# A change to a kernel

A Trainium2 kernel in raw Bass. Each change is traced through the code before it is run; then its result is given, and at the end why.

## The inputs

From the reference program:

~~~python
D_MODEL = 1024
BATCH = 1
SEQ = 512
DEPTH = 1
DEC_BATCH = 1
DEC_SEQ = 1024
PAST_LEN = 128
N_MEM = 256
GRID_W = 64
HEAD_DIM = 64
D_MIX = D_MODEL
D_SGU = D_MIX // 2
SGU_HEADS = D_SGU // HEAD_DIM
D_NA = D_MIX - D_SGU
NA_HEADS = D_NA // HEAD_DIM
D_IN = 2 * D_SGU + 3 * D_NA
CHUNK = 128
NA_KH_MAX = 8
NA_KW = 16
NA_QCOLS = 16
NA_KCOLS = 2 * NA_KW
N_COL_BLOCKS = GRID_W // NA_QCOLS
XA_HEADS = 4
XA_HEAD_DIM = 128
D_XA = XA_HEADS * XA_HEAD_DIM
N_GROUPS = 4
EXPERTS_PER_GROUP = 8
N_EXPERTS = N_GROUPS * EXPERTS_PER_GROUP
TOP_K_IN_GROUP = 2
D_EXPERT = 128
EPS = 1e-6
kernel_name = 'hymba_gmlp_natten_hmoe_encoder'
_drawn_inputs = setup_inputs
def setup_inputs(seed: int = 0) -> dict:
    key = jax.random.key(seed)
    ks = jax.random.split(key, 32)
    nrm = lambda k, shape, s: jax.random.normal(k, shape, jnp.float32) * s
    gain = lambda k, shape: 1.0 + 0.02 * jax.random.normal(k, shape, jnp.float32)
    L = DEPTH
    return {
        'x_prompt': nrm(ks[0], (BATCH, SEQ, D_MODEL), 1.0),
        'x_sample': nrm(ks[1], (DEC_BATCH, DEC_SEQ, D_MODEL), 1.0),
        'mem_prompt': nrm(ks[2], (BATCH, N_MEM, D_MODEL), 1.0),
        'mem_sample': nrm(ks[3], (DEC_BATCH, N_MEM, D_MODEL), 1.0),
        'g_mix': gain(ks[4], (L, D_MODEL)),
        'w_in': nrm(ks[5], (L, D_MODEL, D_IN), D_MODEL ** -0.5),
        'g_sgu_v': gain(ks[6], (L, D_SGU)),
        'sgu_w': nrm(ks[7], (L, SGU_HEADS, CHUNK, CHUNK), CHUNK ** -0.5),
        'sgu_b': 1.0 + nrm(ks[8], (L, SGU_HEADS, CHUNK), 0.02),
        'na_rpb': nrm(ks[9], (L, NA_HEADS, 2 * NA_KH_MAX - 1, 2 * NA_KW - 1), 0.1),
        'g_out_a': gain(ks[10], (L, D_SGU)),
        'g_out_b': gain(ks[11], (L, D_NA)),
        'w_out': nrm(ks[12], (L, D_MIX, D_MODEL), D_MIX ** -0.5),
        'g_xattn': gain(ks[13], (L, D_MODEL)),
        'g_mem': gain(ks[14], (L, D_MODEL)),
        'w_xq': nrm(ks[15], (L, D_MODEL, D_XA), D_MODEL ** -0.5),
        'w_xkv': nrm(ks[16], (L, D_MODEL, 2 * D_XA), D_MODEL ** -0.5),
        'w_xo': nrm(ks[17], (L, D_XA, D_MODEL), D_XA ** -0.5),
        'g_moe': gain(ks[18], (L, D_MODEL)),
        'w_router_group': nrm(ks[19], (L, D_MODEL, N_GROUPS), D_MODEL ** -0.5),
        'w_router_expert': nrm(ks[20], (L, D_MODEL, N_EXPERTS), D_MODEL ** -0.5),
        'w_exp_gate': nrm(ks[21], (L, N_EXPERTS, D_MODEL, D_EXPERT), D_MODEL ** -0.5),
        'w_exp_up': nrm(ks[22], (L, N_EXPERTS, D_MODEL, D_EXPERT), D_MODEL ** -0.5),
        'w_exp_down': nrm(ks[23], (L, N_EXPERTS, D_EXPERT, D_MODEL), D_EXPERT ** -0.5),
        'g_final': gain(ks[24], (D_MODEL,)),
    }
def setup_inputs(seed=0):
    import zlib
    import numpy as np
    out = dict(_drawn_inputs(seed))
    spreads = {}
    factors = {'g_sgu_v': 3.302,
     'sgu_b': 3.382,
     'g_out_a': 2.897,
     'g_out_b': 2.825,
     'g_xattn': 8.0,
     'g_mem': 5.429,
     'g_final': 8.114,
     'g_moe': 8.0}
    for name, (base, spread) in spreads.items():
        noise = np.random.default_rng([zlib.crc32(name.encode()), seed]).standard_normal(out[name].shape)
        drawn = base * np.exp(spread * noise) if base else spread * noise
        out[name] = __import__('jax').numpy.asarray(drawn.astype(out[name].dtype))
    for name, factor in factors.items():
        out[name] = (out[name] * factor).astype(out[name].dtype)
    return out
~~~

## The kernel

This version passes the check below. Parts that the changes do not touch are left out, as marked.

~~~python
import concourse.bass as bass
from concourse import mybir
from contextlib import ExitStack
F32 = mybir.dt.float32
F32R = mybir.dt.float32r
I32 = mybir.dt.int32
ALU = mybir.AluOpType
ACT = mybir.ActivationFunctionType
AX = mybir.AxisListType.X
P = 128
D = 1024
KT = D // P
SEQ_P, SEQ_S = 512, 1024
T = SEQ_P + SEQ_S
NT = T // P
CH = 512
NCH = T // CH
N_MEM = 256
HALF = 512
NH = 8
HD = 64
NPAIR = NH // 2
GW = 64
KC = 32
QC = 16
QROWS = 4
GTOK = QROWS * GW
NKG = T // GTOK
KREL = 12
XH = 4
NG, EPG = 4, 8
# ... lines 32 to 45 left out
def hymba_encoder(nc, a, y_prompt, y_sample):
    ctx = ExitStack()
    with ctx:
        def sem(name):
            return ctx.enter_context(nc.semaphore(name))
        def pair(name):
            return [sem(f"{name}_{j}") for j in range(2)]
        used = [0]
        def at(kb, *shape, dt=F32):
            used[0] += 1
            base = nc.sbuf_base + (-nc.sbuf_base) % 32
            return nc.alloc_sbuf_tensor_at(f"at_{kb}_{used[0]}".replace(".", "_"), [P, *shape], dt, offset=base + int(kb * 1024))[:]
# ... lines 58 to 60 left out
        y_mix = dram("y_mix", [T, 2 * HALF])
# ... lines 62 to 86 left out
        sq_junk = at(186, HALF)
        x_junk0, x_junk = at(168, D), at(188, D)
        sgu_nat = at(188, NH, P)
        sgu_wT = at(194, NH, P)
        gv_row = at(198, HALF)
        na_bias = at(96, NPAIR, 3, KREL, KC)
        na_bias_row = at(114, NPAIR, 3, KREL, KC)
        w_qk = [at(132 + 4 * j, KT, P) for j in range(2)]
        w_qk_hi = [at(kb, KT, P, dt=F32R) for kb in (140, 194)]
        w_qk_lo = [at(132 + 4 * j, KT, P, dt=F32R) for j in range(2)]
        xT_hi = [at(16 * n, KT, CH, dt=F32R) for n in range(NCH)]
# ... lines 98 to 100 left out
        qk = at(144, NH, T)
        vals = at(0, NKG * 4, HALF)
        q_diag = [at(132 + 2 * j, 4, 2, QC, QROWS) for j in range(2)]
        na_o = [at(136 + j, 4, HD) for j in range(2)]
        na_p = [at(138 + 3 * j, 2, KREL * KC) for j in range(2)]
# ... lines 106 to 124 stand in the diff
        w_xo_hi = at(176, XH, D, dt=F32R)
        w_xo_lo = at(144, XH, D, dt=F32R)
# ... lines 127 to 135 stand in the diff
        gate = at(205, 2, NT)
        slot = at(205.25, 2, NT, dt=I32)
        slot_src = at(205.5, NBLK, dt=I32)
# ... lines 139 to 153 left out
        first_g = at(193.6875, NG)
        first_e = at(193.75, EPG)
        token = [at(193.8125, NT), at(193.9375, NT)]
        before = at(184.25, P)
# ... lines 158 to 178 left out
        w_in_here = [sem(f"w_in_here_{n}") for n in range(3)]
        w_v_here = sem("w_v_here")
        consts_here = sem("consts_here")
        sgu_w_here = sem("sgu_w_here")
        x_here = pair("x_here")
        w_qk_here = pair("w_qk_here")
        pad_here, bias_here = sem("pad_here"), sem("bias_here")
        vals_here = pair("vals_here")
        v_stored, ya_stored = pair("v_stored"), pair("ya_stored")
        na_stored = pair("na_stored")
        const_made, ident_made, fill_made, bias_neg = (sem(n) for n in ("const_made", "ident_made", "fill_made", "bias_neg"))
        x_sq, x_eps, x_rs, xs_ready, xt_done = (pair(n) for n in ("x_sq", "x_eps", "x_rs", "xs_ready", "xt_done"))
        xf_evac = sem("xf_evac")
        sgu_t, sgu_evac = sem("sgu_t"), sem("sgu_evac")
        v_done, u_done, v_gelu, u_gelu, v_sq, v_eps, v_rs, vn_ready, mix_done, mix_bias, ya_mul, ya_sq, ya_eps, ya_rs, yan_ready = (
            sem(n) for n in ("v_done", "u_done", "v_gelu", "u_gelu", "v_sq", "v_eps", "v_rs", "vn_ready", "mix_done",
                             "mix_bias", "ya_mul", "ya_sq", "ya_eps", "ya_rs", "yan_ready"))
        att_done, att_copied = sem("att_done"), sem("att_copied")
        chunk0_done, qk_done, qk_evac_v, qk_evac_s = sem("chunk0_done"), pair("qk_done"), pair("qk_evac_v"), pair("qk_evac_s")
        hi_made, lo_made = sem("hi_made"), sem("lo_made")
        zeroed, diag_ready, s_done, s_biased, p_exp, s_rcp = (
# ... lines 200 to 206 stand in the diff
        mem_here = pair("mem_here")
        n_sq, n_eps, n_rs, n_ready, nt_done, nt_evac = (sem(n) for n in ("n_sq", "n_eps", "n_rs", "n_ready", "nt_done", "nt_evac"))
        xn_stored = pair("xn_stored")
        mm_done, mm_evac = sem("mm_done"), sem("mm_evac")
        sx_done, sx_max, sx_neg, px_exp, sx_rcp, px_ready, ptx_done, ptx_evac = (
            sem(n) for n in ("sx_done", "sx_max", "sx_neg", "px_exp", "sx_rcp", "px_ready", "ptx_done", "ptx_evac"))
        route, route_exp, exp_done, chosen, route_const, count_done, slot_ready = (
            sem(n) for n in ("route", "route_exp", "exp_done", "chosen", "route_const", "count_done", "slot_ready"))
        slots_done, table_ready = (
            sem(n) for n in ("slots_done", "table_ready"))
        w_e_here = [sem(f"w_e_here_{n}") for n in range(RING)]
        xg_here = [sem(f"xg_here_{n}") for n in range(RING)]
        xgt_done, xg_hi, xg_lo, gu_done, e_silu, e_act, act_turned, act_evac, y_done, y_evac_s, y_evac_v = (
            sem(n) for n in ("xgt_done", "xg_hi", "xg_lo", "gu_done", "e_silu", "e_act", "act_turned", "act_evac",
                             "y_done", "y_evac_s", "y_evac_v"))
        y_sent = pair("y_sent")
        f_add, f_out = sem("f_add"), sem("f_out")
        yg_here, out_sent = [sem(f"yg_here_{n}") for n in range(AHEAD)], sem("out_sent")
        TPC = CH // P
# ... lines 226 to 310 left out
        def overflow_blocks(eng, body):
            used = eng.value_load(over_n[0:1, 0:1], min_val=0, max_val=NOVER)
            with eng.Fori(0, NOVER // RING) as i:
# ... lines 314 to 316 left out
        NSTEP = 2 * NKG
        def is_first(i, j):
            return isinstance(i, int) and i == 0 and j == 0
        W_UVV_PLACE = {1: 1, 0: 3, 2: 4}
        def split_x(t):
            return 2 if isinstance(t, int) and t == 0 else 4 + t
        def split_xT(n):
            return 4 + NT + (0 if n == 0 else n + 1)
        def split_w_qk(i, j):
# ... lines 326 to 335 stand in the diff
        def split_expert_at(e, h):
            return SPLIT_W_XO + 1 + XH * NCH + 2 * e + h
        def make_hi(act, place, hi, x):
            nc.scalar.activation(hi, x, ACT.Copy).then_inc(hi_made, 1)
        def make_lo(dve, place, lo, x, hi):
            dve.wait_ge(hi_made, place + 1)
            nc.vector.tensor_tensor(lo, x, hi.bitcast(F32), ALU.subtract).then_inc(lo_made, 1)
# ... lines 343 to 348 left out
        def first_then_loop(eng, n, body):
            body(0)
            with eng.Fori(1, n) as i:
                body(i)
# ... lines 353 to 369 left out
        def _(sp):
# ... lines 371 to 373 left out
            sp.dma_start(w_uvv[1][:, 0:KT // 2], w_in[:, 0:KT // 2, HALF:2 * HALF]).then_inc(w_v_here, 16)
            sp.dma_start(w_uvv[1][:, KT // 2:], w_in[:, KT // 2:, HALF:2 * HALF]).then_inc(w_in_here[1], 16)
# ... lines 376 to 383 left out
            sp.dma_start(w_uvv[0], w_in[:, :, 0:HALF]).then_inc(w_in_here[0], 16)
            sp.dma_start(w_uvv[2], w_in[:, :, 4 * HALF:5 * HALF]).then_inc(w_in_here[2], 16)
            rpb = a["na_rpb"][0]
            sp.wait_ge(fill_made, 1)
            sp.dma_start(pad_t[0:NH * 15, 39:55], rpb.rearrange("h r c -> (h r) c")[:, 7:23]).then_inc(pad_here, 16)
            sp.wait_ge(pad_here, 16)
            sp.dma_start(rpb_pad, pad_t[0:NH * 15, :]).then_inc(pad_here, 16)
# ... lines 391 to 407 left out
            def channel_tiles(i):
                for j in range(2):
                    sp.wait_ge(qk_done[j], i)
                    sp.dma_start(w_qk[j], w_in[:, :, bass.ds(2 * HALF + (2 * i + j) * P, P)]).then_inc(w_qk_here[j], 16)
# ... lines 412 to 436 left out
            sp.wait_ge(chunk0_done, NH)
            load_vals(0, 0, 2)
            for j in range(2):
                sp.wait_ge(qk_done[j], NH // 2)
            load_vals(1, 2, 4)
            def store_group(hp, g):
                sp.wait_ge(o_evac, 4 * (NKG * hp + g + 1))
                for half in range(2):
                    dst = y_mix[g * GTOK:(g + 1) * GTOK, bass.ds(HALF + (2 * hp + half) * HD, HD)]
                    sp.dma_start(dst.rearrange("(n q) d -> q n d", n=4),
                                 na_o[g % 2][half * HD:(half + 1) * HD]).then_inc(na_stored[g % 2], 16)
            def head_pair(hp):
                for g in range(NKG):
                    store_group(hp, g)
            def load_w_out(part):
                n, k = part // KT, part % KT
                sp.dma_start(w_out[n][:, k], a["w_out"][0][k * P:(k + 1) * P, n * HALF:(n + 1) * HALF]).then_inc(w_out_here, 16)
            for g in range(NKG):
                store_group(0, g)
                for part in range(3 * g, min(3 * g + 3, 2 * KT)):
# ... lines 457 to 495 stand in the diff
                sp.dma_start(w_gu[n][:, 1], a["w_exp_up"][0, one].rearrange("e (k p) f -> p (e k) f", p=P)).then_inc(w_e_here[n], 16)
            def load_down(e, n):
# ... lines 498 to 504 stand in the diff
            for n in range(first_moe, len(norms)):
                t = norms[n][1]
                sp.wait_ge(n_ready, n + 1)
                sp.dma_start(xn_moe[t * P:(t + 1) * P], hs[n % 2]).then_inc(xn_stored[n % 2], 16)
                if t == TPC - 1:
                    sp.wait_ge(mm_done, n_groups["q", NCH - 1, XH - 1] + 1)
# ... lines 511 to 538 left out
            for t in range(NT):
# ... lines 540 to 543 left out
                g, base = t // 2, 0 if t < SEQ_P // P else SEQ_P // GTOK
# ... lines 545 to 552 left out
        def _(pool):
# ... lines 554 to 586 left out
            pool.wait_ge(bias_here, 16 * 3 * QC)
# ... lines 588 to 595 left out
            for j in range(2):
                pool.wait_ge(qk_done[j], NH // 2)
# ... lines 598 to 600 left out
            for j in range(2):
                pool.wait_ge(qk_evac_v[j], 2 * (NH // 2))
                pool.wait_ge(qk_evac_s[j], NH // 2)
            def head_pair(hp):
                for g in range(NKG):
                    pool.wait_ge(s_done, 2 * (NSTEP * hp + max(2 * g - 2, 0)))
                    for half in range(2):
                        rows = slice(half * HD, (half + 1) * HD)
                        q = qk[rows, hp, g * GTOK:(g + 1) * GTOK].rearrange("p (r n c) -> p n c r", n=4, c=QC)
                        pool.tensor_copy(q_diag[g % 2][rows, :, half], q).then_inc(diag_ready, 1)
            first_then_loop(pool, NPAIR, head_pair)
# ... lines 612 to 617 stand in the diff
            for dst, pattern, base, cm in ((iota_e, [[P, NE]], 0, 0), (iota_b, [[1, NOVER]], 0, 0),
                                           (iota_j, [[P, NT - 1]], P, 0), (first_g, [[-1, NG]], NG, 0),
                                           (first_e, [[-1, EPG]], EPG, 0), (token[0], [[P, NT]], -2 * T, 1), (token[1], [[P, NT]], -T, 1)):
                pool.iota(dst, pattern=pattern, base=base, channel_multiplier=cm,
# ... lines 622 to 626 left out
            pool.affine_select(out=before, in_=before, compare_op=ALU.is_gt, fill=0.0, base=0,
                               pattern=[[1, P]], channel_multiplier=-1).then_inc(route_const, 1)
            for dst, pattern in ((iota_p, [[1, P]]), (iota_blk, [[P, NBLK]])):
                pool.iota(dst, pattern=pattern, base=0, channel_multiplier=0, allow_small_or_imprecise_dtypes=True).then_inc(route_const, 1)
# ... lines 631 to 664 left out
        def _(act):
            def square_x(i, j):
# ... lines 667 to 671 left out
                nc.scalar.activation(x_junk0 if first else x_junk, x_in[j], ACT.Square,
                                     scale=D ** -0.5, accum_out=ms[:, j:j + 1]).then_inc(x_sq[j], 1)
# ... lines 674 to 692 left out
            def tile_work(i, j, last):
# ... lines 694 to 713 left out
                act.dma_start(v_att[bass.ds(t * P, P)], v_st[j]).then_inc(v_stored[j], 16)
# ... lines 715 to 733 left out
            def channel_tiles(i, last=False):
                for j in range(2):
                    act.wait_ge(qk_done[j], i + 1)
                    nc.scalar.activation(qk[:, 2 * i + j, CH:2 * CH], bank[3 * j + 1][:], ACT.Copy).then_inc(qk_evac_s[j], 1)
# ... lines 738 to 740 left out
            with act.Fori(1, NH // 2 - 1) as i:
                channel_tiles(i)
            channel_tiles(NH // 2 - 1, True)
            def head_pair(hp):
                base = NSTEP * hp
                def exps(s):
                    width = len(NA_GROUPS[s // 2][0]) * P
                    for n in range(2):
                        act.wait_ge(s_biased, 2 * (base + s) + n + 1)
                        p = na_p[s % 2][:, n, 0:width]
                        nc.scalar.activation(p, p, ACT.Exp, bias=na_st[:, 2 * (s % 2) + n:2 * (s % 2) + n + 1], scale=-1.0,
                                             accum_out=na_st[:, 4 + 2 * (s % 2) + n:5 + 2 * (s % 2) + n]).then_inc(p_exp, 1)
                def evac_pT(s):
                    width = len(NA_GROUPS[s // 2][0]) * P
                    act.wait_ge(pt_done, base + s + 1)
                    act.wait_ge(o_done, base + s - 1 if s >= 1 else base)
                    nc.scalar.activation(na_pT[s % 2][:, 0, 0:width], bank[4][:, 0:width], ACT.Copy).then_inc(pt_evac_s, 1)
                for s in range(NSTEP + 1):
                    if s < NSTEP:
# ... lines 760 to 766 stand in the diff
                nc.scalar.activation(yb_junk, y_cat[j][:, HALF:], ACT.Square, scale=HALF ** -0.5,
                                     accum_out=ms[:, j:j + 1]).then_inc(x_sq[j], 1)
            def split_y_tile(i, j):
# ... lines 770 to 784 stand in the diff
                if not last:
                    split_y_tile(*((i, 1) if j == 0 else (i + 1, 0)))
            out_tiles(act, out_tile)
            def source(n):
                kind, t = norms[n]
                return mem_in[n] if kind == "mem" else H[:, t]
# ... lines 791 to 799 left out
            for what, n in order:
                if what == "sq":
# ... lines 802 to 807 left out
                    nc.scalar.activation(hs[n % 2], source(n), ACT.Square, scale=D ** -0.5,
                                         accum_out=ms[:, 4 + n % 2:5 + n % 2]).then_inc(n_sq, 1)
                elif what == "mm" and groups[n][0] == "o":
                    c, h = groups[n][1:]
                    act.wait_ge(mm_done, n + 1)
# ... lines 813 to 819 stand in the diff
                        act.wait_ge(ptx_done, n - 3)
                    for h in range(2):
                        k = 2 * (n % 4) + h
# ... lines 823 to 825 left out
                elif what == "PT":
                    c, t, hp = n // 8, (n % 8) // 2, n % 2
                    act.wait_ge(ptx_done, n + 1)
                    if n % 8 == 0 and c > 0:
                        act.wait_ge(mm_done, n_groups["o", c - 1, XH - 1] + 1)
                    nc.scalar.activation(pT_x[:, 2 * hp:2 * hp + 2, :, t * P:(t + 1) * P],
                                         bank[2 + n % 2][:].rearrange("p (h m t) -> p h m t", h=2, m=2), ACT.Copy).then_inc(ptx_evac, 1)
            act.wait_ge(route_exp, 1)
            nc.scalar.activation(rs8[1][:, :, 0:NG], rs8[0][:, :, 0:NG], ACT.Exp).then_inc(exp_done, 1)
# ... lines 835 to 858 left out
            def evac_y(b, j, half):
                act.wait_ge(y_done, b + 1)
                act.wait_ge(y_sent[j], 16 * half)
                nc.scalar.activation(y_st[j][:, 0:HALF], bank[5][:], ACT.Copy).then_inc(y_evac_s, 1)
# ... lines 863 to 890 left out
        def _(dve):
# ... lines 892 to 923 left out
            def tile_work(i, j, last):
# ... lines 925 to 938 left out
                nc.vector.tensor_tensor(mixed.rearrange("p (h d) -> p h d", h=NH), bank[5][:].rearrange("p (h d) -> p h d", h=NH),
                                        sgu_b.unsqueeze(2).to_broadcast([P, NH, HD]), ALU.add).then_inc(mix_bias, 1)
# ... lines 941 to 954 left out
            def channel_tiles(i, last=False):
                for j in range(2):
                    dve.wait_ge(qk_done[j], i + 1)
                    for n in (0, 2):
                        nc.vector.tensor_copy(qk[:, 2 * i + j, n * CH:(n + 1) * CH], bank[3 * j + n][:]).then_inc(qk_evac_v[j], 1)
# ... lines 960 to 965 left out
            dve.wait_ge(bias_here, 16 * 3 * QC + 16 * 2 * NH * QROWS)
            def head_pair(hp):
                base = NSTEP * hp
                def scores(s):
                    keys, first, row_masked = NA_GROUPS[s // 2]
                    width = len(keys) * P
                    kind = s % 2
                    bias = (na_bias_row if row_masked else na_bias)[:, hp, kind:kind + 2, first:first + width // KC].rearrange("p n r c -> p n (r c)")
                    for n in range(2):
                        dve.wait_ge(s_done, 2 * (base + s) + n + 1)
                        if n == 0:
                            dve.wait_ge(pt_done, base + s - 1 if s >= 1 else base)
                        k = 2 * (s % 2) + n
                        nc.vector.tensor_tensor_reduce(na_p[s % 2][:, n, 0:width], bank[k][:, 0:width], bias[:, n], -NA_SCALE, 3.0e38,
                                                       ALU.add, ALU.min, accum_out=na_st[:, k:k + 1]).then_inc(s_biased, 1)
                def evac_pT(s):
                    width = len(NA_GROUPS[s // 2][0]) * P
                    dve.wait_ge(p_exp, 2 * (base + s + 1))
                    dve.wait_ge(o_evac, 2 * (base + s - 1) if s >= 1 else 2 * base)
                    nc.vector.reciprocal(na_st[:, 8 + 2 * (s % 2):10 + 2 * (s % 2)], na_st[:, 4 + 2 * (s % 2):6 + 2 * (s % 2)]).then_inc(s_rcp, 1)
                    dve.wait_ge(pt_done, base + s + 1)
                    dve.wait_ge(o_done, base + s - 1 if s >= 1 else base)
                    nc.vector.tensor_copy(na_pT[s % 2][:, 1, 0:width], bank[5][:, 0:width]).then_inc(pt_evac_v, 1)
                def evac_o(s):
                    g = s // 2
                    dve.wait_ge(o_done, base + s + 1)
                    dve.wait_ge(s_rcp, base + s + 1)
                    if s % 2 == 0:
                        dve.wait_ge(na_stored[g % 2], 32 * (3 * hp + g // 2))
                    for half in range(2):
                        rows = slice(half * HD, (half + 1) * HD)
                        o = bank[6 + s % 2][rows, 0:2 * P].rearrange("p (n d) -> p n d", n=2)[:, :, half * HD:(half + 1) * HD]
                        r = na_st[rows, 8 + 2 * (s % 2):10 + 2 * (s % 2)].unsqueeze(2).to_broadcast([HD, 2, HD])
                        nc.vector.tensor_tensor(na_o[g % 2][rows, 2 * (s % 2):2 * (s % 2) + 2], o, r, ALU.mult).then_inc(o_evac, 1)
# ... lines 1000 to 1011 stand in the diff
            def gain_evac(dst, n, gain, done, first_bank=0):
                g = gain[:, 4 * n:4 * n + 4].unsqueeze(2).to_broadcast([P, 4, P])
                nc.vector.tensor_tensor(dst, bank[first_bank + n][:].rearrange("p (k t) -> p k t", k=4), g, ALU.mult).then_inc(done, 1)
            def evac_yT(i, j):
                dve.wait_ge(yt_done[j], i + 1)
                if not is_first(i, j):
                    dve.wait_ge(wo_done, 2 * i + j - 1)
                for n in range(2):
# ... lines 1020 to 1031 stand in the diff
                    evac_yT(*nxt)
                    split_y_tile(*nxt)
                if not last_pair:
                    scale_y(i + 1, j)
# ... lines 1036 to 1038 left out
                for n in range(2):
                    cols = slice(n * HALF, (n + 1) * HALF)
                    nc.vector.tensor_tensor(H[:, t, cols], bank[2 + 2 * j + n][:], x_res[j][:, cols], ALU.add).then_inc(h_added[j], 1)
            out_tiles(dve, add_rows)
            for what, n in order:
                if what == "pre":
# ... lines 1045 to 1047 left out
                    if kind == "moe":
                        dve.wait_ge(consts_here, 16 * 8)
                        nc.vector.scalar_tensor_tensor(hs[n % 2], H[:, t], r, gm_row, ALU.mult, ALU.mult).then_inc(n_ready, 1)
                    else:
                        nc.vector.tensor_scalar(hs[n % 2], mem_in[n] if kind == "mem" else H[:, t], r, None, ALU.mult).then_inc(n_ready, 1)
                elif what == "T":
# ... lines 1054 to 1057 left out
                    elif kind == "h":
                        if t % TPC == 0 and t > 0:
                            dve.wait_ge(mm_done, n_groups["q", t // TPC - 1, XH - 1] + 1)
# ... lines 1061 to 1069 left out
                elif what == "mm":
# ... lines 1071 to 1081 left out
                    elif kind == "route":
                        nc.vector.tensor_copy(logit[:, which[0]], b[:, 0:NG + NE]).then_inc(mm_evac, 1)
# ... lines 1084 to 1249 left out
        def _(pe):
# ... lines 1251 to 1295 left out
            def channel_tiles(i):
                for j in range(2):
                    pe.wait_ge(lo_made, split_w_qk(i, j) + 1)
                    pe.wait_ge(qk_evac_v[j], 2 * i)
                    pe.wait_ge(qk_evac_s[j], i)
                    for n in range(NCH):
                        c = slice(n * CH, (n + 1) * CH)
                        if is_first(i, j):
                            pe.wait_ge(lo_made, split_xT(n) + 1)
# ... lines 1305 to 1310 left out
            for j in range(2):
                pe.wait_ge(qk_evac_v[j], NH)
                pe.wait_ge(qk_evac_s[j], NH // 2)
            def head_pair(hp):
                base = NSTEP * hp
                def scores(s):
                    g = s // 2
                    keys = NA_GROUPS[g][0]
                    if s % 2 == 0:
                        pe.wait_ge(diag_ready, 2 * (NKG * hp + g + 1))
                    pe.wait_ge(s_biased, 2 * (base + s) - 2 if s >= 1 else 2 * base)
                    for n in range(2):
                        block = 2 * (s % 2) + n
                        q = q_diag[g % 2][:, block].rearrange("p h c r -> p (h c r)")
                        row0 = keys[0] * QROWS
                        k = qk[:, NPAIR + hp].rearrange("p (r c) -> p r c", c=GW)
                        k = k[:, row0:row0 + QROWS * len(keys), COL_START[block]:COL_START[block] + KC]
                        nc.tensor.matmul(bank[2 * (s % 2) + n][:, 0:P * len(keys)], q, k, start=True, stop=True).then_inc(s_done, 1)
                def transpose_p(s):
                    nk = len(NA_GROUPS[s // 2][0])
                    pe.wait_ge(p_exp, 2 * (base + s + 1))
                    pe.wait_ge(pt_evac_s, base + s)
                    pe.wait_ge(pt_evac_v, base + s)
                    for n in range(2):
                        for k in range(nk):
                            last = nc.tensor.transpose(bank[4 + n][:, k * P:(k + 1) * P], na_p[s % 2][:, n, k * P:(k + 1) * P], ident)
                    last.then_inc(pt_done, 1)
                def values(s):
                    keys = NA_GROUPS[s // 2][0]
                    pe.wait_ge(pt_evac_s, base + s + 1)
                    pe.wait_ge(pt_evac_v, base + s + 1)
                    pe.wait_ge(vals_here[min(keys[0] // 2, 1)], 16 * 4 * QROWS)
                    pe.wait_ge(o_evac, 2 * (base + s - 1) if s >= 1 else 2 * base)
                    for n in range(2):
                        for k, kg in enumerate(keys):
                            last = nc.tensor.matmul(bank[6 + s % 2][:, n * P:(n + 1) * P], na_pT[s % 2][:, n, k * P:(k + 1) * P],
                                                    vals[:, 4 * kg + 2 * (s % 2) + n, bass.ds(hp * P, P)],
                                                    start=(k == 0), stop=(k == len(keys) - 1))
                    last.then_inc(o_done, 1)
# ... lines 1350 to 1368 stand in the diff
                elif not last:
                    transpose_y(i + 1, 0)
                t = 2 * i + j
# ... lines 1372 to 1379 stand in the diff
            tiles(pe, out_tile)
            for j in range(2):
                pe.wait_ge(h_added[j], NT)
            for what, n in stages:
                if what == "T":
# ... lines 1385 to 1389 left out
                    if b == 2 and n > 4:
                        pe.wait_ge(ptx_evac, 8 * NCH)
# ... lines 1392 to 1394 left out
                elif what == "mm":
                    kind, *which = groups[n]
                    b = bank[4 + n % 2]
                    if n >= 2:
                        pe.wait_ge(mm_evac, n - 1)
# ... lines 1400 to 1414 stand in the diff
                        c, h = which
                        pe.wait_ge(ptx_evac, 8 * (c + 1))
                        seq = 0 if c * CH < SEQ_P else 1
                        steps = [(v_mem[:, 2 * seq + m, h * P:(h + 1) * P], pT_x[:, h, m]) for m in range(2)]
                    elif kind == "xo":
                        t, half = which
                        pe.wait_ge(lo_made, SPLIT_W_XO + 1)
                        pe.wait_ge(mm_evac, n_groups["o", t // TPC, XH - 1] + 1)
                        rows, cols = slice(t % TPC * P, (t % TPC + 1) * P), slice(half * HALF, (half + 1) * HALF)
                        split_products(b[:], [(o_hi[:, h, rows], o_lo[:, h, rows], w_xo_hi[:, h, cols], w_xo_lo[:, h, cols])
                                              for h in range(XH)]).then_inc(mm_done, 1)
                        continue
                    else:
                        t = which[0]
                        pe.wait_ge(nt_evac, 2 * (n_norms["moe", t] + 1))
                        b = b[:, 0:NG + NE]
                        steps = [(r_T[t % 2][:, k], w_rt[:, k]) for k in range(KT)]
                    for k, (w, x) in enumerate(steps):
                        mm = nc.tensor.matmul(b if kind == "route" else b[:], w, x, start=(k == 0), stop=(k == len(steps) - 1))
                    mm.then_inc(mm_done, 1)
                elif what == "S":
                    c, t, hp = n // 8, (n % 8) // 2, n % 2
                    seq = 0 if c * CH < SEQ_P else 1
                    pe.wait_ge(mm_evac, n_groups["q", c, XH - 1] + 1)
# ... lines 1439 to 1457 left out
            pe.wait_ge(ptx_evac, 8 * NCH)
# ... lines 1459 to 1476 left out
            def gate_up(b):
                j = b % 2
                pe.wait_ge(lo_made, split_expert_at(b, 1) + 1 - XH * NCH)
# ... lines 1480 to 1537 left out
~~~

## The check

Each version is built for the chip and then run in the instruction-level simulator with its race detector on. The run must end, and the outputs must be finite and agree with the reference within bounds. A version can fail by a data race, a semaphore race, a deadlock, NaN or inf, wrong values, a read of memory that it has not written, or a refusal by the build. The simulator fills memory that was never written with NaN and refuses most reads of bytes that still belong to an earlier tile.

## Change 1, to the kernel above

~~~diff
--- before.py
+++ after.py
@@ -106,19 +106,19 @@
         na_pT = [at(194 + 3 * j, 2, KREL * KC) for j in range(2)]
         H = at(0, NT, D)
         w_out = [at(48 + 16 * n, KT, HALF) for n in range(2)]
-        w_out_hi = [at(kb, KT, HALF, dt=F32R) for kb in (80, 128)]
+        w_out_hi = [at(kb, KT, HALF, dt=F32R) for kb in (80, 168)]
         w_out_lo = [at(48 + 16 * n, KT, HALF, dt=F32R) for n in range(2)]
-        y_cat = [at(96 + 4 * j, D) for j in range(2)]
-        x_res = [at(104 + 4 * j, D) for j in range(2)]
-        y_T = [at(112 + 4 * j, KT, P) for j in range(2)]
-        y_hi = [at(176 + 4 * j, KT, P, dt=F32R) for j in range(2)]
-        y_lo = [at(112 + 4 * j, KT, P, dt=F32R) for j in range(2)]
+        y_cat = [at(144 + 4 * j, D) for j in range(2)]
+        x_res = [at(96 + 4 * j, D) for j in range(2)]
+        y_T = [at(116 + 4 * j, KT, P) for j in range(2)]
+        y_hi = [at(kb, KT, P, dt=F32R) for kb in (202, 104)]
+        y_lo = [at(116 + 4 * j, KT, P, dt=F32R) for j in range(2)]
         yb_junk = at(200, HALF)
-        mem_in = [at(kb, D) for kb in (120, 124, 184, 188)]
-        w_xkv = at(144, KT, D)
+        mem_in = [at(kb, D) for kb in (108, 112, 184, 188)]
+        w_xk, w_xv = at(128, KT, HALF), at(152, KT, HALF)
         mem_T = at(64, KT, 4 * P)
-        k_mem = at(128, XH, 4 * P)
-        v_mem = at(136, 4, HALF)
+        k_mem = at(96, XH, 4 * P)
+        v_mem = at(104, 4, HALF)
         hs = [at(194 + 4 * j, D) for j in range(2)]
         w_xq = at(80, KT, HALF)
         w_xo = at(144, XH, D)
@@ -127,9 +127,9 @@
         h_T = at(48, KT, CH)
         q_x = [at(160, XH, CH), at(96 + 24, XH, CH)]
         p_x = [at(72 + 2 * n, 2, N_MEM) for n in range(4)]
-        pT_x = at(96, XH, 2, CH)
+        pT_x = at(128, XH, 2, CH)
         o_hi, o_lo = at(64, XH, CH, dt=F32R), at(112, XH, CH, dt=F32R)
-        gm_row = at(136, D)
+        gm_row = at(104, D)
         r_T = [at(168 + 4 * j, KT, P) for j in range(2)]
         w_rt = at(202, KT, NG + NE)
         logit = at(203.25, NT, NG + NE)
@@ -200,7 +200,7 @@
             sem(n) for n in ("zeroed", "diag_ready", "s_done", "s_biased", "p_exp", "s_rcp"))
         pt_done, pt_evac_s, pt_evac_v, o_done, o_evac = (
             sem(n) for n in ("pt_done", "pt_evac_s", "pt_evac_v", "o_done", "o_evac"))
-        w_out_here, w_kv_rt_xo_here, w_xq_here = (sem(n) for n in ("w_out_here", "w_kv_rt_xo_here", "w_xq_here"))
+        w_out_here, w_kv_xo_here, w_xq_rt_here = (sem(n) for n in ("w_out_here", "w_kv_xo_here", "w_xq_rt_here"))
         y_here, xr_here = pair("y_here"), pair("xr_here")
         yb_ready, yt_done = pair("yb_ready"), pair("yt_done")
         yT_evac, wo_done, h_added = sem("yT_evac"), sem("wo_done"), pair("h_added")
@@ -326,10 +326,10 @@
             if is_first(i, j):
                 return split_xT(0) + 1
             return 4 + NT + NCH + 2 * i + j
-        def split_w_out(n):
-            return 4 + NT + NCH + NH + 2 * n
+        def split_w_out(n, k):
+            return 4 + NT + NCH + NH + KT * n + k
         def split_y(t):
-            return 4 + NT + NCH + NH + (1 if isinstance(t, int) and t == 0 else 2 + t)
+            return 4 + NT + NCH + NH + 2 * KT + t
         SPLIT_W_XO = split_y(NT - 1) + 1
         def split_o(c, h):
             return SPLIT_W_XO + 1 + XH * c + h
@@ -457,39 +457,47 @@
                     load_w_out(part)
             with sp.Fori(1, NPAIR - 1) as hp:
                 head_pair(hp)
-            for g in range(NKG - 1):
-                store_group(NPAIR - 1, g)
-            def load_rows(i, j, x_rows):
-                if not (isinstance(i, int) and i == 0):
+            def load_rows(i, j):
+                if i > 0:
                     sp.wait_ge(yt_done[j], i)
-                sp.dma_start(y_cat[j], y_mix[bass.ds((2 * i + j) * P, P)]).then_inc(y_here[j], 16)
-                if not (isinstance(i, int) and i == 0):
+                sp.dma_start(y_cat[j], y_mix[(2 * i + j) * P:(2 * i + j + 1) * P]).then_inc(y_here[j], 16)
+                if i > 0:
                     sp.wait_ge(h_added[j], 2 * i)
-                x_rows = x_rows.rearrange("(r n c) d -> n c r d", n=4, c=QC)
+                x_rows = a["x_prompt"][0] if i < SEQ_P // GTOK else a["x_sample"][0]
+                row0 = (i if i < SEQ_P // GTOK else i - SEQ_P // GTOK) * GTOK
+                x_rows = x_rows[row0:row0 + GTOK].rearrange("(r n c) d -> n c r d", n=4, c=QC)
                 for n in range(2):
                     sp.dma_start(x_res[j][n * HD:(n + 1) * HD], x_rows[2 * j + n]).then_inc(xr_here[j], 16)
+            for g in range(3):
+                store_group(NPAIR - 1, g)
             for j in range(2):
                 sp.wait_ge(ya_stored[j], 16 * 2 * NT // 2)
             sp.wait_ge(na_stored[0], 32 * (3 * (NPAIR - 1) + 1))
-            sp.wait_ge(s_biased, 2 * NPAIR * NSTEP)
-            for j in range(2):
-                load_rows(0, j, a["x_prompt"][0][0:GTOK])
-            store_group(NPAIR - 1, NKG - 1)
+            for j in range(2):
+                load_rows(0, j)
+            for g in range(3, NKG):
+                store_group(NPAIR - 1, g)
             for j in range(2):
                 sp.wait_ge(na_stored[j], 16 * 2 * NPAIR * NKG // 2)
-            sp.dma_start(w_xkv, a["w_xkv"][0].rearrange("(k p) n -> p k n", p=P)).then_inc(w_kv_rt_xo_here, 16)
-            sp.dma_start(w_rt[:, :, 0:NG], a["w_router_group"][0].rearrange("(k p) n -> p k n", p=P)).then_inc(w_kv_rt_xo_here, 16)
-            sp.dma_start(w_rt[:, :, NG:], a["w_router_expert"][0].rearrange("(k p) n -> p k n", p=P)).then_inc(w_kv_rt_xo_here, 16)
+            for j in range(2):
+                load_rows(1, j)
+            w_xkv = a["w_xkv"][0].rearrange("(k p) n -> p k n", p=P)
+            sp.dma_start(w_xk, w_xkv[:, :, 0:HALF]).then_inc(w_kv_xo_here, 16)
+            for j in range(2):
+                load_rows(2, j)
+            sp.dma_start(w_xv, w_xkv[:, :, HALF:]).then_inc(w_kv_xo_here, 16)
+            for j in range(2):
+                load_rows(3, j)
             for n, rows in enumerate((a["mem_prompt"][0], a["mem_sample"][0])):
                 for j in range(2):
                     sp.dma_start(mem_in[2 * n + j], rows[j * P:(j + 1) * P]).then_inc(mem_here[j], 16)
-            for j in range(2):
-                load_rows(1, j, a["x_prompt"][0][GTOK:2 * GTOK])
-            with sp.Fori(2, NT // 2) as i:
+            for i in range(4, NT // 2):
                 for j in range(2):
-                    load_rows(i, j, a["x_sample"][0][bass.ds(i * GTOK - SEQ_P, GTOK)])
+                    load_rows(i, j)
             sp.wait_ge(wo_done, NT)
-            sp.dma_start(w_xq, a["w_xq"][0].rearrange("(k p) n -> p k n", p=P)).then_inc(w_xq_here, 16)
+            sp.dma_start(w_xq, a["w_xq"][0].rearrange("(k p) n -> p k n", p=P)).then_inc(w_xq_rt_here, 16)
+            sp.dma_start(w_rt[:, :, 0:NG], a["w_router_group"][0].rearrange("(k p) n -> p k n", p=P)).then_inc(w_xq_rt_here, 16)
+            sp.dma_start(w_rt[:, :, NG:], a["w_router_expert"][0].rearrange("(k p) n -> p k n", p=P)).then_inc(w_xq_rt_here, 16)
             def load_gate_up(e, n):
                 one = slice(e, e + 1) if isinstance(e, int) else bass.ds(e, 1)
                 sp.dma_start(w_gu[n][:, 0], a["w_exp_gate"][0, one].rearrange("e (k p) f -> p (e k) f", p=P)).then_inc(w_e_here[n], 16)
@@ -498,7 +506,7 @@
                 one = slice(e, e + 1) if isinstance(e, int) else bass.ds(e, 1)
                 sp.dma_start(w_dn[n], a["w_exp_down"][0, one].rearrange("e p d -> (e p) d")).then_inc(w_e_here[n], 16)
             sp.wait_ge(mm_done, 2 * XH)
-            sp.dma_start(w_xo, a["w_xo"][0].rearrange("(k p) n -> p k n", p=P)).then_inc(w_kv_rt_xo_here, 16)
+            sp.dma_start(w_xo, a["w_xo"][0].rearrange("(k p) n -> p k n", p=P)).then_inc(w_kv_xo_here, 16)
             sp.wait_ge(mm_done, n_groups["o", 0, XH - 1] + 1)
             sp.dma_start(gm_row, a["g_moe"][0].partition_broadcast(P)).then_inc(consts_here, 16)
             first_moe = n_norms["moe", 0]
@@ -612,6 +620,7 @@
             def rsqrt_pair(i, j):
                 n = i + 1 + NT // 2
                 rsqrt(j, x_sq[j], n, x_eps[j], n, x_rs[j])
+            pool.wait_ge(diag_ready, 2 * NPAIR * NKG)
             tiles(pool, lambda i, j, last: rsqrt_pair(i, j))
             for n in range(len(norms)):
                 rsqrt(4 + n % 2, n_sq, n + 1, n_eps, n + 1, n_rs)
@@ -760,7 +769,11 @@
                         exps(s)
                     if s >= 1:
                         evac_pT(s - 1)
-            first_then_loop(act, NPAIR, head_pair)
+                    if hp in (1, NPAIR - 1) and s < KT:
+                        n = int(hp == NPAIR - 1)
+                        make_hi(act, split_w_out(n, s), w_out_hi[n][:, s], w_out[n][:, s])
+                    if hp == NPAIR - 1 and s in (NSTEP - 3, NSTEP - 2):
+                        square_y(0, s - (NSTEP - 3))
             def square_y(i, j):
                 act.wait_ge(y_here[j], 16 * (i + 1))
                 act.wait_ge(x_sq[1 - j], NT // 2 + i + j)
@@ -770,15 +783,11 @@
                 t = 2 * i + j
                 act.wait_ge(yT_evac, 2 * (t + 1))
                 make_hi(act, split_y(t), y_hi[j], y_T[j])
-            for j in range(2):
-                square_y(0, j)
+            head_pair(0)
             act.wait_ge(w_out_here, 16 * 2 * KT)
-            make_hi(act, split_w_out(0), w_out_hi[0], w_out[0])
+            for hp in range(1, NPAIR):
+                head_pair(hp)
             split_y_tile(0, 0)
-            act.wait_ge(pt_done, NPAIR * NSTEP)
-            for j in range(2):
-                act.wait_ge(na_stored[j], 16 * 2 * NPAIR * NKG // 2)
-            make_hi(act, split_w_out(1), w_out_hi[1], w_out[1])
             def out_tile(i, j, last, last_pair):
                 if not last_pair:
                     square_y(i + 1, j)
@@ -813,7 +822,7 @@
                     make_hi(act, split_o(c, h), o_hi[:, h], bank[4 + n % 2][:])
                 elif what == "S":
                     if n == 0:
-                        act.wait_ge(w_kv_rt_xo_here, 64)
+                        act.wait_ge(w_kv_xo_here, 48)
                         make_hi(act, SPLIT_W_XO, w_xo_hi, w_xo)
                     act.wait_ge(sx_neg, n + 1)
                     if n >= 4:
@@ -1000,12 +1009,17 @@
                 for s in range(NSTEP + 2):
                     if s < NSTEP:
                         scores(s)
+                    if hp == NPAIR - 1 and s == NSTEP:
+                        evac_yT(0, 0)
                     if 1 <= s <= NSTEP:
                         evac_pT(s - 1)
+                    if hp in (1, NPAIR - 1) and 1 <= s <= KT:
+                        n = int(hp == NPAIR - 1)
+                        make_lo(dve, split_w_out(n, s - 1), w_out_lo[n][:, s - 1], w_out[n][:, s - 1], w_out_hi[n][:, s - 1])
                     if s >= 2:
                         evac_o(s - 2)
-            for hp in range(NPAIR):
-                head_pair(hp)
+                    if hp == NPAIR - 1 and s in (NSTEP - 2, NSTEP - 1):
+                        scale_y(0, s - (NSTEP - 2))
             def scale_y(i, j):
                 dve.wait_ge(x_rs[j], NT // 2 + i + 1)
                 nc.vector.tensor_scalar(y_cat[j][:, HALF:], y_cat[j][:, HALF:], rs[:, j:j + 1], None, ALU.mult).then_inc(yb_ready[j], 1)
@@ -1020,12 +1034,9 @@
                     gain_evac(y_T[j][:, 4 * n:4 * n + 4], n, g_out, yT_evac)
             def split_y_tile(i, j):
                 make_lo(dve, split_y(2 * i + j), y_lo[j], y_T[j], y_hi[j])
-            for j in range(2):
-                scale_y(0, j)
-            make_lo(dve, split_w_out(0), w_out_lo[0], w_out[0], w_out_hi[0])
-            evac_yT(0, 0)
+            for hp in range(NPAIR):
+                head_pair(hp)
             split_y_tile(0, 0)
-            make_lo(dve, split_w_out(1), w_out_lo[1], w_out[1], w_out_hi[1])
             def add_rows(i, j, last, last_pair):
                 if not last:
                     nxt = (i, 1) if j == 0 else (i + 1, 0)
@@ -1350,19 +1361,21 @@
                 for s in range(NSTEP + 2):
                     if s < NSTEP:
                         scores(s)
+                    if isinstance(hp, int) and hp == NPAIR - 1 and s == NSTEP:
+                        pe.wait_ge(s_biased, 2 * (base + NSTEP - 1))
+                        transpose_y(0, 0)
                     if 1 <= s <= NSTEP:
                         transpose_p(s - 1)
                     if s >= 2:
                         values(s - 2)
-            first_then_loop(pe, NPAIR, head_pair)
-            pe.wait_ge(o_evac, 2 * NPAIR * NSTEP)
             def transpose_y(i, j):
                 pe.wait_ge(yb_ready[j], i + 1)
                 pe.wait_ge(yT_evac, 2 * (2 * i + j))
                 for k in range(KT):
                     last = nc.tensor.transpose(bank[k // 4][:, (k % 4) * P:(k % 4 + 1) * P], y_cat[j][:, k * P:(k + 1) * P], ident)
                 last.then_inc(yt_done[j], 1)
-            transpose_y(0, 0)
+            first_then_loop(pe, NPAIR - 1, head_pair)
+            head_pair(NPAIR - 1)
             def out_tile(i, j, last):
                 if j == 0:
                     transpose_y(i, 1)
@@ -1372,8 +1385,6 @@
                 pe.wait_ge(lo_made, split_y(t) + 1)
                 pe.wait_ge(h_added[j], 2 * i)
                 for n in range(2):
-                    if n == 1 and is_first(i, j):
-                        pe.wait_ge(lo_made, split_w_out(1) + 1)
                     mm = split_products(bank[2 + 2 * j + n][:], [(y_hi[j][:, k], y_lo[j][:, k], w_out_hi[n][:, k], w_out_lo[n][:, k])
                                                                  for k in range(KT)])
                 mm.then_inc(wo_done, 1)
@@ -1400,15 +1411,15 @@
                     if kind == "k_mem":
                         h = which[0]
                         if h == 0:
-                            pe.wait_ge(w_kv_rt_xo_here, 48)
+                            pe.wait_ge(w_kv_xo_here, 32)
                         pe.wait_ge(nt_evac, 2 * 4)
-                        steps = [(w_xkv[:, k, h * P:(h + 1) * P], mem_T[:, k]) for k in range(KT)]
+                        steps = [(w_xk[:, k, h * P:(h + 1) * P], mem_T[:, k]) for k in range(KT)]
                     elif kind == "v_mem":
                         m = which[0]
-                        steps = [(mem_T[:, k, m * P:(m + 1) * P], w_xkv[:, k, HALF:]) for k in range(KT)]
+                        steps = [(mem_T[:, k, m * P:(m + 1) * P], w_xv[:, k]) for k in range(KT)]
                     elif kind == "q":
                         c, h = which
-                        pe.wait_ge(w_xq_here, 16)
+                        pe.wait_ge(w_xq_rt_here, 48)
                         pe.wait_ge(nt_evac, 2 * (n_norms["h", TPC * c + TPC - 1] + 1))
                         steps = [(w_xq[:, k, h * P:(h + 1) * P], h_T[:, k]) for k in range(KT)]
                     elif kind == "o":
~~~

### Trace

**1. The hunks in order.**
- Layout: `w_out_hi[1]` 128→168; `y_cat` to 144, `x_res` to 96, `y_T`/`y_lo` to 116, `y_hi` to 202 and 104. `mem_in[0:2]` go to 108/112. `w_xkv` splits into `w_xk` (128) and `w_xv` (152). `k_mem` 96, `v_mem` 104, `pT_x` 128, `gm_row` 104.
- Semaphores: the router loads move from the `kv` semaphore to the `xq` one.
- Split places: one per k for `w_out`.
- SP: stores and row loads reordered and unrolled.
- Pool: one wait on `diag_ready`.
- ACT and DVE: `w_out` splits and the first y tiles move into head pairs 1 and 3.
- PE: `transpose_y(0, 0)` moves into head pair 3; two waits go.
- Consumers of the renamed weights and semaphores.

**2. Constants.** KT=8, NT=12, NKG=6, NSTEP=12, NPAIR=4. In KiB: `qk` is 144–192, 6 per channel tile, so q is 144–168 and k of pair hp starts at 168+6hp. `na_bias` is 96–114 and `na_bias_row` 114–132, 4.5 per pair. `q_diag`, `na_o` and `na_p` fill 132–144, `na_pT` 194–200, `yb_junk` 200–202.

**3. `w_out_hi[1]`, 168–184, written during pair 3.** Does it hit live keys? Strips s=0..7 end at 184; k of pair 3 is 186–192. Strips 6 and 7 hit pair 2's keys (180–186). ACT writes after `exps(s)`, which waited `s_biased` ≥ 2*(36+s)+n+1, after `s_done` of every pair-2 score. Closed. `w_out_hi[0]`, 80–96, is written in pair 1, after `act.wait_ge(w_out_here, 16 * 2 * KT)`; that wait sits after `head_pair(0)`, so SP's group stores for pair 0 can finish and no cycle forms.

**4. Early row load.** SP issues stores of groups 0, 1, 2, then waits `na_stored[0]` ≥ 32*10 = 320. Groups 0 and 2 both increment `na_stored[0]`; can group 2's increments fill the count early? The Trainium skill's DMA page warns of two DMAs in flight sharing one semaphore. Here group 2's `evac_o(4)` first waits `na_stored[0]` ≥ 32*(9+1), and its store waits `o_evac` ≥ 84, so group 0 has landed before group 2 is issued. Closed by that DVE wait.

`load_rows(0, j)` reads `y_mix` rows 0–255, all of group 0; later stores touch other rows, and the left half is covered by `ya_stored`.

**5. What that load overwrites.** `y_cat` 144–152 covers q of pairs 0 and 1. Pool's copies of those precede pair 3 group 0's `diag_ready`, hence its scores, `o_evac` and store. `x_res` 96–104 covers `na_bias` of pairs 0 and 1 (96–105); pair 3 reads 109.5–114. The removed `s_biased` wait guarded the old places only. `y_T[0]`, 116–120, covers `na_bias_row` of pairs 0 and 1; DVE itself is both reader and writer, and its `p_exp` waits in those pairs, behind ACT's waits on `s_biased`, cover the reads. No overlap is live.

**6. Deadlock in pair 3.** At ACT s=9, `square_y(0,0)` needs `y_here[0]` ≥ 16, hence `evac_o(5)`, which DVE runs in iteration 7. That needs PE `values(5)` and ACT `evac_pT(5)` in iteration 6. All are earlier. SP resumes storing groups 3–5 after two loads without waits (`i > 0` is false), so `evac_o(10)`, which needs group 3 stored, can go on.

DVE's `scale_y(0,0)` at s=10 needs Pool's `rsqrt` after ACT s=9. Pool has left its pair loop by then: its last group waits `s_done` ≥ 2*(36+8) = 88, the scores through s=7. The new `diag_ready` wait is 48, Pool's own total. DVE s=10 also needs `pt_done` 46 and `o_done` 45 from PE iteration 10; these need ACT's `evac_pT(8)`, which ACT issues before the square. `scale_y(0,1)` at s=11 needs ACT s=10 only.

**7. `transpose_y(0,0)` at PE s=12.** It writes banks 0 and 1. Even scores use 0 and 1, the last being s=10. The wait is 2*(36+11) = 94, exactly the end of s=10 on DVE; s=11 lies in banks 2 and 3. `yb_ready[0]` came at DVE s=10. DVE then reaches s=12 and runs `evac_yT(0,0)` before `evac_pT(11)`; PE issues the y transpose before `transpose_p(11)`. The orders agree, so nothing waits backwards. PE then writes banks 4 and 5 while DVE reads 0 and 1; no collision.

**8. The removed PE wait on all `o_evac`.** `out_tile(0,0)` first transposes tile 1 into banks 0 and 1 after `yT_evac` ≥ 2. It then writes banks 2 and 3 after `lo_made` ≥ split_y(0)+1, made by DVE after every head pair. Banks 4 and 5 for tile 1 follow split_y(1), whose hi copy ACT makes after its last `evac_pT`. Closed without the old wait.

**9. Split counters.** With B = 4+12+3+8 = 27, places are B..B+7, B+8..B+15, then B+16+t. ACT makes pair 1's eight, pair 3's eight, then y(0). DVE's `make_lo` follows the same order, one iteration later (`s - 1`). In pair 3 both finish by ACT s=7 and DVE s=8, before any y split. `out_tile` waiting for split_y(0)+1 = 44 covers all sixteen `w_out` parts, so the dropped n==1 wait is implied. Expert places are relative to `SPLIT_W_XO`.

**10. Later weights.** `w_xk`, 128–144, covers attention scratch and is loaded after both `na_stored` reach 192*2 = 384, so all attention is finished. `w_xv`, 152–168, covers dead q and misses `y_cat`. `mem_in` (108–116, 184–192) misses `y_hi[1]` (104–108), `y_T` (116–124) and `w_out_hi[1]`. PE's `w_kv_xo_here` ≥ 32 needs both loads, since `w_xo` is issued only after `mm_done` 8; ACT's 48 adds that one. `w_rt` at 202 lands after `wo_done` 12, when `y_hi[0]` is dead; the first q group waits 48 for `w_xq` and both router parts, and route groups need norms that come after.

**11. Cross-attention memory.** `k_mem` (96–104) replaces `x_res` after PE waited `h_added` ≥ NT. `v_mem` (104–112) replaces `y_hi[1]` and `mem_in[0]`, both consumed by then. `gm_row` covers only the first two `v_mem` rows, used by c=0 alone, and loads after the o groups of c=0. `pT_x` (128–144) replaces `w_xk`, dead after k_mem. `q_x[0]` (160–168) and `w_xo` (144–160) follow the v_mem groups.

**12. Row loop and names.** For i=2 the source is `x_sample` row 0, for i=5 rows 768–1023: right. `yt_done[j]` ≥ i and `h_added[j]` ≥ 2i guard reuse. SP blocks at `load_rows(1)` until tiles 0 and 1 finish, and those do not need `w_xk`. `square_y`, `scale_y`, `evac_yT` and `transpose_y` are defined before the calls that use them. Pair 3 is a Python integer on ACT, DVE and PE.

**13. Left-out lines.** What else sits at 202–206 during the out projection, and where expert weights land beside `gm_row` at 104–108, is not printed.

**14. Weighing.** Printed lines show no fault. The riskiest access is PE's y transpose into banks 0 and 1 inside pair 3, closed by `pe.wait_ge(s_biased, 2 * (base + NSTEP - 1))`. The remaining doubt is an unprinted buffer in the moved regions. The forecast is a pass.

Verdict before the run: it passes the check (chance of passing: 84 in 100).

### Result

The version passed the check. It also gave the right result on a Trainium2 chip.

## Why change 1 passed

A near version failed with a data race:

~~~text
RaceCondition: Single-core race (core 0)
WRITE(at_202_104_152) without proper synchronization with prior op READ(at_200_71_119) which is PE instruction #2439, but this WRITE is only synchronized with PE instructions through #2416. The current op is SDMA packets on HWDGE queue of SP (qSPDynamicHW) engines 0,1,2,3,4,5,6,7,8,9,10,11,12,13,14,15 (#250 on engine 0).
Prior Instruction I-8763 :  PE Matmult out=[dt.float32@bank2_set:[[512, 128], [1, 512]]] in=[dt.float32r@at_48_63_111_set+2048:[[4096, 128], [1, 512]], dt.float32r@at_200_71_119_set+512:[[1024, 128], [1, 128]]] start_tensor_calc=False stop_tensor_calc=False tile_size=(128, 128) tile_position=(0, 0) 
[cut]
~~~

From that version to this one (the hunks that bear on the fault; 4 others are left out):

~~~diff
--- before.py
+++ after.py
@@ -112,7 +112,7 @@
         x_res = [at(96 + 4 * j, D) for j in range(2)]
         y_T = [at(116 + 4 * j, KT, P) for j in range(2)]
-        y_hi = [at(kb, KT, P, dt=F32R) for kb in (200, 104)]
+        y_hi = [at(kb, KT, P, dt=F32R) for kb in (202, 104)]
         y_lo = [at(116 + 4 * j, KT, P, dt=F32R) for j in range(2)]
-        yb_junk = at(204, HALF)
+        yb_junk = at(200, HALF)
         mem_in = [at(kb, D) for kb in (108, 112, 184, 188)]
         w_xk, w_xv = at(128, KT, HALF), at(152, KT, HALF)
@@ -483,10 +483,8 @@
                 load_rows(1, j)
             w_xkv = a["w_xkv"][0].rearrange("(k p) n -> p k n", p=P)
-            sp.dma_start(w_xk, w_xkv[:, :, 0:HALF]).then_inc(w_kv_rt_xo_here, 16)
+            sp.dma_start(w_xk, w_xkv[:, :, 0:HALF]).then_inc(w_kv_xo_here, 16)
             for j in range(2):
                 load_rows(2, j)
-            sp.dma_start(w_xv, w_xkv[:, :, HALF:]).then_inc(w_kv_rt_xo_here, 16)
-            sp.dma_start(w_rt[:, :, 0:NG], a["w_router_group"][0].rearrange("(k p) n -> p k n", p=P)).then_inc(w_kv_rt_xo_here, 16)
-            sp.dma_start(w_rt[:, :, NG:], a["w_router_expert"][0].rearrange("(k p) n -> p k n", p=P)).then_inc(w_kv_rt_xo_here, 16)
+            sp.dma_start(w_xv, w_xkv[:, :, HALF:]).then_inc(w_kv_xo_here, 16)
             for j in range(2):
                 load_rows(3, j)
@@ -498,5 +496,7 @@
                     load_rows(i, j)
             sp.wait_ge(wo_done, NT)
-            sp.dma_start(w_xq, a["w_xq"][0].rearrange("(k p) n -> p k n", p=P)).then_inc(w_xq_here, 16)
+            sp.dma_start(w_xq, a["w_xq"][0].rearrange("(k p) n -> p k n", p=P)).then_inc(w_xq_rt_here, 16)
+            sp.dma_start(w_rt[:, :, 0:NG], a["w_router_group"][0].rearrange("(k p) n -> p k n", p=P)).then_inc(w_xq_rt_here, 16)
+            sp.dma_start(w_rt[:, :, NG:], a["w_router_expert"][0].rearrange("(k p) n -> p k n", p=P)).then_inc(w_xq_rt_here, 16)
             def load_gate_up(e, n):
                 one = slice(e, e + 1) if isinstance(e, int) else bass.ds(e, 1)
@@ -1420,5 +1420,5 @@
                     elif kind == "q":
                         c, h = which
-                        pe.wait_ge(w_xq_here, 16)
+                        pe.wait_ge(w_xq_rt_here, 48)
                         pe.wait_ge(nt_evac, 2 * (n_norms["h", TPC * c + TPC - 1] + 1))
                         steps = [(w_xq[:, k, h * P:(h + 1) * P], h_T[:, k]) for k in range(KT)]
~~~

The most fragile place is the router weight `w_rt`. It takes KT × 36 floats, 1,152 bytes from 202. In this version `y_hi[0]` is 202–206, so the two overlap. Before the change `y_hi` was at 176–184 and no output projection operand lay at 202, so an early `w_rt` load was safe.

What keeps it right now is `sp.wait_ge(wo_done, NT)` before both router loads. Each output tile increments `wo_done` on its last matmul, and the Trainium skill says matmuls complete in program order, so all 12 tiles have finished with `y_hi`.

The near version had `y_hi[0]` at 200–204 and issued the same loads right after `w_xv`, when `load_rows(2, j)` had only awaited `h_added[j]` at 4, tiles 0 to 3. The message fits this pair: a DMA write to `at_202` on SP's queue against PE instruction #2439, which reads `at_200` at +512 elements, 2 KiB in, so `y_hi[0]` k=4 at 202, with `w_out_lo[0]` at `at_48` into bank 2. PE was ordered only through #2416. Swapping `yb_junk` and `y_hi` alone would leave the overlap; the moved loads decide.

The q wait of 48 on `w_xq_rt_here` covers `w_xq` and both router parts, and PE reaches the route groups later. The rule comes from the code and the message.

The trace in hindsight. The forecast was right. Step 10 decided it: "`w_rt` at 202 lands after `wo_done` 12, when `y_hi[0]` is dead" is the ordering that the near version lacked. Steps 4, 6 and 7 close the early row load and the attention overlap.

Step 6 is false in "PE `values(5)` and ACT `evac_pT(5)` in iteration 6": `values(s - 2)` puts `values(5)` in PE iteration 7. That is still possible before ACT's square at s=9, so the conclusion holds. The other counts, 320, 84, 88, 94, 384 and 44, recount correctly.

Step 14 named the y transpose as riskiest; the near run failed at `w_rt`. Step 13's doubt rested on left-out lines; in the simulator, and for the chip's result, no conflict showed.

To carry over. When a scratch buffer moves onto the address of a weight that was loaded early, check that the weight's DMA waits for the last reader of the scratch, and that the weight's consumer waits for the load's new place and semaphore count.
